# Trace of each batched 2176 by 2176 matrix product

A Trainium2 kernel in Tile, and a series of changes to it. Each change is traced through the code, then its result is given.

For each of 8 batches the kernel sums `a[i,k] * b[k,i]`: gpsimd's DMAs load `a` as bf16 into `five` and `a_six` (row 0 of `five` in the first batch comes as fp32 by SP's DMA and is cast), the PE transposes it through three PSUM slots, and ScalarE and VectorE copy the 26 tiles into `at`. For the first seven batches `b` then overwrites `five` and `b_six`, and VectorE multiplies it with `at` and reduces into `sums`. For the last batch `b` arrives in nine pieces, split between PE matmuls accumulating in `trace_ps`, whose diagonal is summed, and VectorE reductions into `late`. Inside one critical section hand-written semaphores order everything: load counts, `moved` to release the PE, `free` and `made` for the slots, and `product` before buffers are reused.

## The reference

~~~python
import numpy as np
def setup_inputs():
    B, N = 8, 2176
    return {
        "a": np.random.randn(B, N, N).astype(np.float32),
        "b": np.random.randn(B, N, N).astype(np.float32),
    }
def reference(a, b):
    prod = np.matmul(a, b)
    traces = np.diagonal(prod, axis1=1, axis2=2).sum(axis=-1)
    return traces.astype(np.float32)
import numpy as _np_drawn
_drawn = setup_inputs
def setup_inputs():
    _np_drawn.random.seed(228853995)
    return _drawn()
~~~

## The kernel

This version passes the check below.

~~~python
from contextlib import ExitStack
import concourse.bass as bass
import concourse.tile as tile
from concourse import mybir
from concourse._compat import with_exitstack
class Counted:
    def __init__(self, nc, name):
        self.sem, self.count = nc.alloc_semaphore(name), 0
    def by(self, ins, n=1):
        ins.then_inc(self.sem, n)
        self.count += n
        return self.count
@with_exitstack
def kernel_body(
    ctx: ExitStack,
    tc: tile.TileContext,
    a: bass.AP,
    b: bass.AP,
    out: bass.AP,
):
    nc = tc.nc
    P = 128
    BATCH, N, N2 = a.shape
    assert N == N2 and N % P == 0
    NT = N // P
    SIX, FIVE = 6, 5
    TWICE = 2 * SIX
    assert TWICE + FIVE == NT
    LAST = BATCH - 1
    bf16 = mybir.dt.bfloat16
    f32 = mybir.dt.float32
    MUL, ADD = mybir.AluOpType.mult, mybir.AluOpType.add
    SLOTS = 3
    HALF = 8 * P
    const = ctx.enter_context(tc.tile_pool(name="const", bufs=1))
    big = ctx.enter_context(tc.tile_pool(name="big", bufs=1))
    psum = ctx.enter_context(tc.tile_pool(name="psum", bufs=1, space=bass.MemoryType.PSUM))
    at = big.tile([P, NT, N], bf16, tag="at")
    a_six = big.tile([P, TWICE, N], bf16, tag="a_six")
    b_six = big.tile([P, TWICE, N], bf16, tag="b_six")
    five = big.tile([P, FIVE, N], bf16, tag="five")
    identity32 = const.tile([P, P], f32, tag="identity32")
    identity16 = const.tile([P, P], bf16, tag="identity16")
    ones = const.tile([P, 1], f32, tag="ones")
    sums = const.tile([P, 2 * LAST], f32, tag="sums")
    late = const.tile([P, 8], f32, tag="late")
    diagonal = const.tile([P, P], bf16, tag="diagonal")
    result = const.tile([P, BATCH], f32, tag="result")
    slots = [psum.tile([P, 8, P], f32, tag=f"aT{k}", name=f"aT{k}") for k in range(SLOTS)]
    trace_ps = psum.tile([P, P], f32, tag="trace")
    total = psum.tile([1, 2 * LAST + 1], f32, tag="total")
    groups = [(0, SIX), (SIX * P, SIX), (TWICE * P, FIVE)]
    def tiles_of(rows, start, m):
        words = rows.bitcast(f32)
        dst = at[:, :, start:start + P * m].rearrange("q v (p r) -> q v p r", r=m)
        pairs, singles = [], []
        for first, bm in groups:
            v = first // P
            if bm % 2 == 0:
                for t in range(bm // 2):
                    pairs.append((v + 2 * t, first // 2 + t, bm // 2))
            else:
                singles += [(v + r, first + r, bm) for r in range(bm)]
        for v, c0, step in pairs:
            yield (
                [(f32, r, words[:, r, c0:c0 + step * (P - 1) + 1:step]) for r in range(m)],
                dst[:, v:v + 2, :, :],
                lambda ps: ps[:, 0:m, :].bitcast(bf16).rearrange("q r (p s) -> q s p r", s=2),
            )
        each = 16 // m
        for at0 in range(0, len(singles), each):
            some = singles[at0:at0 + each]
            yield (
                [
                    (bf16, n * m + r, rows[:, r, c0:c0 + step * (P - 1) + 1:step])
                    for n, (_, c0, step) in enumerate(some) for r in range(m)
                ],
                dst[:, some[0][0]:some[0][0] + len(some), :, :],
                lambda ps, k=len(some): ps.bitcast(bf16).rearrange("q a b -> q (a b)")[
                    :, 0:k * m * P
                ].rearrange("q (n r p) -> q n p r", r=m, p=P),
            )
    six_tiles = [
        t for g in range(2)
        for t in tiles_of(a_six[:, g * SIX:(g + 1) * SIX, :], g * SIX * P, SIX)
    ]
    five_tiles = list(tiles_of(five, TWICE * P, FIVE))
    tiles = five_tiles + six_tiles
    EACH, HEAD = len(tiles), len(five_tiles)
    NECK = HEAD + len(six_tiles) // 2
    on_vector = [n for n in range(EACH) if n % 4 == 3]
    on_scalar = [n for n in range(EACH) if n % 4 != 3]
    def flat(t):
        return t.rearrange("p r k -> p (r k)")
    def six(src):
        return src[0:TWICE * P, :].rearrange("(g p r) k -> p g (r k)", g=2, r=SIX)
    def rows_of(src, start, m, r0, r1):
        return src[start:start + P * m, :].rearrange("(p r) k -> p (r k)", r=m)[:, r0 * N:r1 * N]
    by_twos = "p (g r) k -> p g (r k)"
    def last_b(v):
        if v < TWICE:
            return b_six[:, v, :]
        return five[:, v - TWICE, :]
    class Piece:
        def __init__(self, v0, v1, lo=0, hi=N):
            self.v0, self.v1, self.lo, self.hi = v0, v1, lo, hi
            t, base = (b_six, 0) if v0 < TWICE else (five, TWICE)
            start, m = next((s, m) for s, m in groups if s <= v0 * P < s + m * P)
            r0, r1 = v0 - start // P, v1 - start // P
            assert r1 <= m and (v1 - v0 == 1 or (lo, hi) == (0, N))
            self.dst = flat(t[:, v0 - base:v1 - base, :])[:, lo:hi + (v1 - v0 - 1) * N]
            src = b[LAST, start:start + P * m, :].rearrange("(p r) k -> p (r k)", r=m)
            self.src = src[:, r0 * N + lo:(r1 - 1) * N + hi]
    pieces = [
        Piece(TWICE, NT), Piece(0, 6), Piece(6, 8), Piece(8, 9), Piece(9, 10), Piece(10, 11),
        Piece(11, 12, 6 * P, N), Piece(11, 12, 2 * P, 6 * P), Piece(11, 12, 0, 2 * P),
    ]
    shares = [
        (0, FIVE * N, 0), (0, 3 * N, 7), (0, 0, 7), (0, 0, 6), (0, N, 6), (HALF, N, 2),
        (6 * P, 11 * P, 0), (0, 0, 0), (0, 0, 0),
    ]
    with tc.tile_critical(no_gpsimd_drain=True):
        def counted(name):
            return Counted(nc, name)
        first_row, unread = counted("first_row"), nc.alloc_semaphore("unread")
        d_a6, d_a5, d_b6, d_b5 = (counted(f"load_{x}") for x in ("a6", "a5", "b6", "b5"))
        d_a12 = counted("load_a12")
        d_late = [counted(f"late{n}") for n in range(len(pieces))]
        zeros, ready, cast = counted("zeros"), counted("ready"), counted("cast")
        moved, made = nc.alloc_semaphore("moved"), nc.alloc_semaphore("made")
        free = [nc.alloc_semaphore(f"free{k}") for k in range(SLOTS)]
        scalar_done, vector_done = counted("scalar_done"), counted("vector_done")
        product, early, added = counted("product"), counted("early"), counted("added")
        parts, summed, resulted = counted("parts"), counted("summed"), counted("resulted")
        stored, issued = counted("stored"), counted("issued")
        sp = nc.sync
        words = flat(b_six[:, 0:2, :].bitcast(f32))
        first_row.by(sp.dma_start(out=words, in_=rows_of(a[0], TWICE * P, FIVE, 0, 1)), 16)
        for n in range(BATCH):
            if n == 0:
                sp.wait_ge(cast.sem, 2)
            sp.wait_ge(d_a5.sem, 16 * (n + 1))
            sp.sem_inc(moved)
            sp.wait_ge(d_a6.sem, 16 * (n + 1))
            sp.sem_inc(moved)
            if n == LAST:
                sp.wait_ge(d_a12.sem, 16)
            sp.sem_inc(moved)
        gp = nc.gpsimd
        def fetch(count, dst, src):
            count.by(gp.dma_start(out=dst, in_=src), 16)
        for n in range(BATCH):
            if n == 0:
                fetch(d_a5, flat(five[:, 1:, :]), rows_of(a[0], TWICE * P, FIVE, 1, FIVE))
                fetch(d_a6, a_six.rearrange(by_twos, g=2), six(a[0]))
                gp.wait_ge(zeros.sem, 2)
                for t in (identity32, identity16):
                    ready.by(gp.affine_select(
                        out=t, in_=t, compare_op=mybir.AluOpType.not_equal, fill=1.0, base=0,
                        pattern=[[-1, P]], channel_multiplier=1,
                    ))
            else:
                gp.wait_ge(product.sem, 2 * n - 1)
                fetch(d_a5, flat(five), rows_of(a[n], TWICE * P, FIVE, 0, FIVE))
                gp.wait_ge(made, EACH * n)
                if n < LAST:
                    fetch(d_a6, a_six.rearrange(by_twos, g=2), six(a[n]))
                else:
                    for g, load in enumerate((d_a6, d_a12)):
                        fetch(
                            load, flat(a_six[:, g * SIX:(g + 1) * SIX, :]),
                            rows_of(a[n], g * SIX * P, SIX, 0, SIX),
                        )
            gp.wait_ge(made, EACH * n + HEAD)
            if n < LAST:
                fetch(d_b5, flat(five), rows_of(b[n], TWICE * P, FIVE, 0, FIVE))
                if n == 0:
                    gp.wait_ge(cast.sem, 2)
                else:
                    gp.wait_ge(product.sem, 2 * n)
                fetch(d_b6, b_six.rearrange(by_twos, g=2), six(b[n]))
                continue
            for k, piece in enumerate(pieces):
                if k == 1:
                    gp.wait_ge(product.sem, 2 * n)
                fetch(d_late[k], piece.dst, piece.src)
        for _ in range(20):
            gp.sem_inc(unread)
        gp.drain()
        pe = nc.tensor
        pe.wait_ge(ready.sem, 3)
        for k in range(SLOTS):
            pe.sem_inc(free[k])
        with pe.Fori(0, BATCH):
            for n, (moves, _, _) in enumerate(tiles):
                if n in (0, HEAD, NECK):
                    pe.wait_ge(moved, 1).then_inc(moved, -1)
                ps = slots[n % SLOTS]
                pe.wait_ge(free[n % SLOTS], 1).then_inc(free[n % SLOTS], -1)
                for dtype, place, src in moves:
                    if dtype == f32:
                        last = pe.transpose(ps[:, place, :], src, identity32)
                    else:
                        ps16 = ps.bitcast(bf16).rearrange("q a b -> q (a b)")
                        last = pe.transpose(ps16[:, place * P:(place + 1) * P], src, identity16)
                last.then_inc(made, 1)
        pe.wait_ge(product.sem, 2 * LAST)
        early.by(pe.matmul(total[:, 0:2 * LAST], ones, sums, start=True, stop=True))
        pe.wait_ge(scalar_done.sem, BATCH)
        pe.wait_ge(vector_done.sem, BATCH)
        work = []
        for k, (piece, (lo, hi, more)) in enumerate(zip(pieces, shares)):
            mine = []
            for v in range(piece.v0, piece.v1):
                row = last_b(v)
                for c in range(piece.lo, piece.hi, P):
                    if not lo <= (v - piece.v0) * N + c < hi:
                        mine.append((k, at[:, v, c:c + P], row[:, c:c + P]))
            work += mine
            if more:
                x = at[:, TWICE - 1, :]
                work += [(k, x[:, 0:P], x[:, 0:4 * P])] * more
        waited, real = -1, [w for w in work if w[2].shape[-1] == P]
        for w in work:
            k, x, y = w
            if k != waited:
                pe.wait_ge(d_late[k].sem, 16)
                waited = k
            if y.shape[-1] == P:
                ins = pe.matmul(trace_ps, x, y, start=w is real[0], stop=w is real[-1])
            else:
                pe.matmul(slots[0][:, 0:4, :], x, y, start=True, stop=True)
        added.by(ins)
        middle = N // 2
        act = nc.scalar
        act.wait_ge(first_row.sem, 16)
        cast.by(act.copy(out=five[:, 0, :middle], in_=words[:, :middle]))
        for n in range(BATCH):
            for t in on_scalar:
                _, dst, view = tiles[t]
                if t == on_scalar[0] and n:
                    act.wait_ge(product.sem, 2 * n)
                act.wait_ge(made, EACH * n + t + 1)
                ins = act.copy(out=dst, in_=view(slots[t % SLOTS]))
                if t != on_scalar[-1]:
                    ins.then_inc(free[t % SLOTS], 1)
                else:
                    scalar_done.by(ins)
        dve = nc.vector
        ready.by(dve.memset(ones, 1.0))
        for t in (identity32, identity16):
            zeros.by(dve.memset(t, 0.0))
        dve.wait_ge(first_row.sem, 16)
        cast.by(dve.tensor_copy(out=five[:, 0, middle:], in_=words[:, middle:]))
        def multiply_reduce(x, y, acc, out=None):
            return dve.tensor_tensor_reduce(
                out=x if out is None else out, in0=x, in1=y, scale=1.0, scalar=0.0,
                op0=MUL, op1=ADD, accum_out=acc,
            )
        for n in range(BATCH):
            for t in on_vector:
                _, dst, view = tiles[t]
                if t == on_vector[0] and n:
                    dve.wait_ge(product.sem, 2 * n)
                dve.wait_ge(made, EACH * n + t + 1)
                ins = dve.tensor_copy(out=dst, in_=view(slots[t % SLOTS]))
                if t != on_vector[-1]:
                    ins.then_inc(free[t % SLOTS], 1)
                else:
                    vector_done.by(ins)
            dve.wait_ge(vector_done.sem, n + 1).then_inc(free[on_vector[-1] % SLOTS], 1)
            dve.wait_ge(scalar_done.sem, n + 1).then_inc(free[on_scalar[-1] % SLOTS], 1)
            if n == LAST:
                continue
            for k, (load, t, v0) in enumerate(((d_b5, five, TWICE), (d_b6, b_six, 0))):
                dve.wait_ge(load.sem, 16 * (n + 1))
                product.by(multiply_reduce(
                    flat(at[:, v0:v0 + t.shape[1], :]), flat(t), sums[:, 2 * n + k:2 * n + k + 1],
                ))
        dve.wait_ge(early.sem, 1)
        dve.reduce_sum(
            out=result[:1, 0:LAST],
            in_=total[:, 0:2 * LAST].rearrange("o (b n) -> o b n", n=2),
            axis=mybir.AxisListType.X,
        )
        cols = 0
        for k, (piece, (lo, hi, _)) in enumerate(zip(pieces, shares)):
            if hi > lo:
                dve.wait_ge(d_late[k].sem, 16)
                t, base = (b_six, 0) if piece.v0 < TWICE else (five, TWICE)
                x = flat(at[:, piece.v0:piece.v1, :])[:, lo:hi]
                y = flat(t[:, piece.v0 - base:piece.v1 - base, :])[:, lo:hi]
                parts.by(multiply_reduce(x, y, late[:, cols:cols + 1]))
                cols += 1
        dve.wait_ge(added.sem, 1)
        parts.by(multiply_reduce(identity32, trace_ps, late[:, cols:cols + 1], out=diagonal))
        cols += 1
        for c in range(cols):
            pe.wait_ge(parts.sem, c + 1)
            ins = pe.matmul(
                total[:, 2 * LAST:], ones, late[:, c:c + 1], start=c == 0, stop=c == cols - 1,
            )
        summed.by(ins)
        dve.wait_ge(summed.sem, 1)
        resulted.by(dve.tensor_copy(out=result[:1, LAST:], in_=total[:, 2 * LAST:]))
        sp.wait_ge(resulted.sem, 1)
        stored.by(sp.dma_start(
            out=out.rearrange("(a b) -> a b", a=1), in_=result[:1, :],
        ), 16)
        sp.wait_ge(stored.sem, 16)
_INS = ['a', 'b']
_OUTS = [((8,), 'float32')]
def kernel(**inputs):
    import numpy as _np
    import concourse.bacc as _bacc
    import concourse.tile as _tile
    from concourse import mybir as _mybir
    from concourse.bass_utils import run_bass_kernel_spmd as _run
    nc = _bacc.Bacc("TRN2", target_bir_lowering=False, num_devices=1)
    arrays, args = {}, []
    for name in _INS:
        a = _np.ascontiguousarray(inputs[name])
        if a.dtype.kind in "iu":
            a = a.astype(_np.int64)
        arrays[f"in_{name}_dram"] = a
        args.append(nc.dram_tensor(f"in_{name}_dram", a.shape, _mybir.dt.from_np(a.dtype), kind="ExternalInput").ap())
    for i, (shape, dtype) in enumerate(_OUTS):
        dt = _mybir.dt.from_np(_np.dtype(dtype))
        args.append(nc.dram_tensor(f"out_{i}_dram", shape, dt, kind="ExternalOutput").ap())
    with _tile.TileContext(nc) as tc:
        kernel_body(tc, *args)
    r = _run(nc, [arrays], core_ids=[0])
    got = tuple(r.results[0][f"out_{i}_dram"] for i in range(len(_OUTS)))
    return got[0]
~~~

## The check

Each version is built for the chip and then run in the instruction-level simulator with its race detector on. The run must end, and the outputs must be finite and agree with the reference within bounds. A version can fail by a data race (a PSUM bank conflict among them), a semaphore race, a deadlock, NaN or inf, wrong values, a read of memory that it has not written, or a refusal by the build. The simulator fills memory that was never written with NaN and refuses most reads of bytes that still belong to an earlier tile. Tile gives a tile its slot at its first write; tiles of one tag take their slots in the order in which the code first writes them, while other ready work may be reordered; a deadlock over slots is found when the kernel is built.

## Change 1, to the kernel above

~~~diff
--- before.py
+++ after.py
@@ -119,14 +119,17 @@
         (0, FIVE * N, 0), (0, 3 * N, 7), (0, 0, 7), (0, 0, 6), (0, N, 6), (HALF, N, 2),
         (6 * P, 11 * P, 0), (0, 0, 0), (0, 0, 0),
     ]
+    words = flat(b_six[:, 0:2, :].bitcast(f32))
+    nc.scalar.dma_start(out=words, in_=rows_of(a[0], TWICE * P, FIVE, 0, 1))
+    nc.scalar.copy(out=five[:, 0, :], in_=words)
     with tc.tile_critical(no_gpsimd_drain=True):
         def counted(name):
             return Counted(nc, name)
-        first_row, unread = counted("first_row"), nc.alloc_semaphore("unread")
+        unread = nc.alloc_semaphore("unread")
         d_a6, d_a5, d_b6, d_b5 = (counted(f"load_{x}") for x in ("a6", "a5", "b6", "b5"))
         d_a12 = counted("load_a12")
         d_late = [counted(f"late{n}") for n in range(len(pieces))]
-        zeros, ready, cast = counted("zeros"), counted("ready"), counted("cast")
+        zeros, ready = counted("zeros"), counted("ready")
         moved, made = nc.alloc_semaphore("moved"), nc.alloc_semaphore("made")
         free = [nc.alloc_semaphore(f"free{k}") for k in range(SLOTS)]
         scalar_done, vector_done = counted("scalar_done"), counted("vector_done")
@@ -134,11 +137,7 @@
         parts, summed, resulted = counted("parts"), counted("summed"), counted("resulted")
         stored, issued = counted("stored"), counted("issued")
         sp = nc.sync
-        words = flat(b_six[:, 0:2, :].bitcast(f32))
-        first_row.by(sp.dma_start(out=words, in_=rows_of(a[0], TWICE * P, FIVE, 0, 1)), 16)
         for n in range(BATCH):
-            if n == 0:
-                sp.wait_ge(cast.sem, 2)
             sp.wait_ge(d_a5.sem, 16 * (n + 1))
             sp.sem_inc(moved)
             sp.wait_ge(d_a6.sem, 16 * (n + 1))
@@ -153,6 +152,7 @@
             if n == 0:
                 fetch(d_a5, flat(five[:, 1:, :]), rows_of(a[0], TWICE * P, FIVE, 1, FIVE))
                 fetch(d_a6, a_six.rearrange(by_twos, g=2), six(a[0]))
+                tc.wait_critical_data_deps()
                 gp.wait_ge(zeros.sem, 2)
                 for t in (identity32, identity16):
                     ready.by(gp.affine_select(
@@ -174,9 +174,7 @@
             gp.wait_ge(made, EACH * n + HEAD)
             if n < LAST:
                 fetch(d_b5, flat(five), rows_of(b[n], TWICE * P, FIVE, 0, FIVE))
-                if n == 0:
-                    gp.wait_ge(cast.sem, 2)
-                else:
+                if n:
                     gp.wait_ge(product.sem, 2 * n)
                 fetch(d_b6, b_six.rearrange(by_twos, g=2), six(b[n]))
                 continue
@@ -231,10 +229,7 @@
             else:
                 pe.matmul(slots[0][:, 0:4, :], x, y, start=True, stop=True)
         added.by(ins)
-        middle = N // 2
         act = nc.scalar
-        act.wait_ge(first_row.sem, 16)
-        cast.by(act.copy(out=five[:, 0, :middle], in_=words[:, :middle]))
         for n in range(BATCH):
             for t in on_scalar:
                 _, dst, view = tiles[t]
@@ -250,8 +245,6 @@
         ready.by(dve.memset(ones, 1.0))
         for t in (identity32, identity16):
             zeros.by(dve.memset(t, 0.0))
-        dve.wait_ge(first_row.sem, 16)
-        cast.by(dve.tensor_copy(out=five[:, 0, middle:], in_=words[:, middle:]))
         def multiply_reduce(x, y, acc, out=None):
             return dve.tensor_tensor_reduce(
                 out=x if out is None else out, in0=x, in1=y, scale=1.0, scalar=0.0,
~~~

The change moves the load and cast of the first row ahead of the critical section, gives the whole cast to ScalarE, drops `first_row` and `cast`, and adds `tc.wait_critical_data_deps()`. Two things are to be checked: whether the PE's first read of `five[:, 0, :]` is ordered after the cast, and whether the first `d_b6` fetch into `b_six` is ordered after the cast has read `words`.

`nc.scalar.copy(out=five[:, 0, :], in_=words)` stands outside the critical section, so Tile tracks it as something the section depends on. By its name and place, `tc.wait_critical_data_deps()` puts the wait for it into gpsimd's stream, ahead of the two `affine_select` instructions. These give `ready` two of its three counts; the memset of `ones` gives the third. The PE opens with `pe.wait_ge(ready.sem, 3)`, so the chain is copy, gpsimd's wait, `ready` at 3, transposes. The other four rows of `five` come under `d_a5`, which SP awaits before `moved`. The two fetches issued ahead of the call write `five[:, 1:, :]` and `a_six`, bytes that the copy does not touch.

`words` lies in `b_six[:, 0:2, :]`. The first `d_b6` fetch comes further down the same gpsimd stream, after the call, and also after `gp.wait_ge(made, EACH * n + HEAD)`, which needs eight PE tiles that themselves follow `ready`. A DMA's waits are made on its issuing sequencer before dispatch, so the copy has finished reading `words` when `b_six` is overwritten.

Verdict: it passes the check.

Result: the version passed the check.

## Change 2, to the kernel above

~~~diff
--- before.py
+++ after.py
@@ -87,7 +87,6 @@
     five_tiles = list(tiles_of(five, TWICE * P, FIVE))
     tiles = five_tiles + six_tiles
     EACH, HEAD = len(tiles), len(five_tiles)
-    NECK = HEAD + len(six_tiles) // 2
     on_vector = [n for n in range(EACH) if n % 4 == 3]
     on_scalar = [n for n in range(EACH) if n % 4 != 3]
     def flat(t):
@@ -116,7 +115,7 @@
         Piece(11, 12, 6 * P, N), Piece(11, 12, 2 * P, 6 * P), Piece(11, 12, 0, 2 * P),
     ]
     shares = [
-        (0, FIVE * N, 0), (0, 3 * N, 7), (0, 0, 7), (0, 0, 6), (0, N, 6), (HALF, N, 2),
+        (0, N, 0), (0, N, 0), (0, 0, 7), (0, 0, 6), (0, 0, 6), (HALF, N, 2),
         (6 * P, 11 * P, 0), (0, 0, 0), (0, 0, 0),
     ]
     with tc.tile_critical(no_gpsimd_drain=True):
@@ -124,7 +123,6 @@
             return Counted(nc, name)
         first_row, unread = counted("first_row"), nc.alloc_semaphore("unread")
         d_a6, d_a5, d_b6, d_b5 = (counted(f"load_{x}") for x in ("a6", "a5", "b6", "b5"))
-        d_a12 = counted("load_a12")
         d_late = [counted(f"late{n}") for n in range(len(pieces))]
         zeros, ready, cast = counted("zeros"), counted("ready"), counted("cast")
         moved, made = nc.alloc_semaphore("moved"), nc.alloc_semaphore("made")
@@ -139,13 +137,9 @@
         for n in range(BATCH):
             if n == 0:
                 sp.wait_ge(cast.sem, 2)
-            sp.wait_ge(d_a5.sem, 16 * (n + 1))
-            sp.sem_inc(moved)
-            sp.wait_ge(d_a6.sem, 16 * (n + 1))
-            sp.sem_inc(moved)
-            if n == LAST:
-                sp.wait_ge(d_a12.sem, 16)
-            sp.sem_inc(moved)
+            for load in (d_a5, d_a6):
+                sp.wait_ge(load.sem, 16 * (n + 1))
+                sp.sem_inc(moved)
         gp = nc.gpsimd
         def fetch(count, dst, src):
             count.by(gp.dma_start(out=dst, in_=src), 16)
@@ -153,6 +147,7 @@
             if n == 0:
                 fetch(d_a5, flat(five[:, 1:, :]), rows_of(a[0], TWICE * P, FIVE, 1, FIVE))
                 fetch(d_a6, a_six.rearrange(by_twos, g=2), six(a[0]))
+                tc.wait_critical_data_deps()
                 gp.wait_ge(zeros.sem, 2)
                 for t in (identity32, identity16):
                     ready.by(gp.affine_select(
@@ -163,14 +158,7 @@
                 gp.wait_ge(product.sem, 2 * n - 1)
                 fetch(d_a5, flat(five), rows_of(a[n], TWICE * P, FIVE, 0, FIVE))
                 gp.wait_ge(made, EACH * n)
-                if n < LAST:
-                    fetch(d_a6, a_six.rearrange(by_twos, g=2), six(a[n]))
-                else:
-                    for g, load in enumerate((d_a6, d_a12)):
-                        fetch(
-                            load, flat(a_six[:, g * SIX:(g + 1) * SIX, :]),
-                            rows_of(a[n], g * SIX * P, SIX, 0, SIX),
-                        )
+                fetch(d_a6, a_six.rearrange(by_twos, g=2), six(a[n]))
             gp.wait_ge(made, EACH * n + HEAD)
             if n < LAST:
                 fetch(d_b5, flat(five), rows_of(b[n], TWICE * P, FIVE, 0, FIVE))
@@ -193,7 +181,7 @@
             pe.sem_inc(free[k])
         with pe.Fori(0, BATCH):
             for n, (moves, _, _) in enumerate(tiles):
-                if n in (0, HEAD, NECK):
+                if n in (0, HEAD):
                     pe.wait_ge(moved, 1).then_inc(moved, -1)
                 ps = slots[n % SLOTS]
                 pe.wait_ge(free[n % SLOTS], 1).then_inc(free[n % SLOTS], -1)
@@ -214,11 +202,11 @@
             for v in range(piece.v0, piece.v1):
                 row = last_b(v)
                 for c in range(piece.lo, piece.hi, P):
-                    if not lo <= (v - piece.v0) * N + c < hi:
+                    if not lo <= c < hi:
                         mine.append((k, at[:, v, c:c + P], row[:, c:c + P]))
             work += mine
             if more:
-                x = at[:, TWICE - 1, :]
+                x = at[:, piece.v1 - 1, :]
                 work += [(k, x[:, 0:P], x[:, 0:4 * P])] * more
         waited, real = -1, [w for w in work if w[2].shape[-1] == P]
         for w in work:
@@ -288,8 +276,11 @@
             if hi > lo:
                 dve.wait_ge(d_late[k].sem, 16)
                 t, base = (b_six, 0) if piece.v0 < TWICE else (five, TWICE)
-                x = flat(at[:, piece.v0:piece.v1, :])[:, lo:hi]
-                y = flat(t[:, piece.v0 - base:piece.v1 - base, :])[:, lo:hi]
+                if piece.v1 - piece.v0 > 1:
+                    x = flat(at[:, piece.v0:piece.v1, :])
+                    y = flat(t[:, piece.v0 - base:piece.v1 - base, :])
+                else:
+                    x, y = at[:, piece.v0, lo:hi], last_b(piece.v0)[:, lo:hi]
                 parts.by(multiply_reduce(x, y, late[:, cols:cols + 1]))
                 cols += 1
         dve.wait_ge(added.sem, 1)
~~~

The change loads `a_six` under `d_a6` alone with two `moved` signals per batch, reassigns `shares`, gives VectorE whole multi-row pieces, takes the extra matmuls' operands from each piece's last row, and adds `tc.wait_critical_data_deps()`. Two things are to be checked: whether PE and VectorE together cover every block of `pieces` once, and whether `moved` covers all of `a_six` before its transposes.

For `Piece(TWICE, NT)` and `Piece(0, 6)` the share is `(0, N, 0)`: `lo <= c < hi` holds for every `c`, so the PE takes nothing, and VectorE takes the unsliced 5 and 6 rows, 187 blocks. VectorE adds 9 blocks of row 10 and 5 of row 11, 201 in all. The PE takes 34 blocks of rows 6 and 7, 17 each of rows 8 and 9, 8 of row 10, and 6, 4 and 2 of row 11: 88. The sum is 289, which is 17 squared.

VectorE overwrites `at` in rows 0 to 5 and 12 to 16, row 10 from column 1024, and row 11 from 768 to 1407. The extra matmuls read columns 0 to 511 of rows 7, 8, 9 and 10, clear of all of these.

Each batch now fetches all twelve rows of `a_six` under `d_a6`, and the next such fetch waits for `made` at `EACH * n`, so one is in flight. SP signals twice per batch, after `d_a5` and after `d_a6`; the PE waits at tiles 0 and 8, so 16 signals meet 16 waits. All work starts inside the critical section, so the added call has nothing earlier to hold for.

Verdict: it passes the check.

Result: the version passed the check.

## Change 3, on top of change 1

~~~diff
--- before.py
+++ after.py
@@ -152,7 +152,6 @@
             if n == 0:
                 fetch(d_a5, flat(five[:, 1:, :]), rows_of(a[0], TWICE * P, FIVE, 1, FIVE))
                 fetch(d_a6, a_six.rearrange(by_twos, g=2), six(a[0]))
-                tc.wait_critical_data_deps()
                 gp.wait_ge(zeros.sem, 2)
                 for t in (identity32, identity16):
                     ready.by(gp.affine_select(
~~~

The change removes the `tc.wait_critical_data_deps()` call that gpsimd's stream held between its first two fetches and the wait on `zeros`. Two things are to be checked: whether the PE's transposes of `five[:, 0, :]` are still ordered after ScalarE's copy into it, and whether the first `d_b6` fetch still overwrites `b_six` only after that copy has read `words`.

The first-row load and `nc.scalar.copy(out=five[:, 0, :], in_=words)` stand before `with tc.tile_critical(no_gpsimd_drain=True):`, so Tile records their accesses: the copy writes row 0 of `five` and reads `words`. The section is one unit for scheduling; its PE transposes read `five` and its fetches write `five` and `b_six`. The dependency on the copy arises from these accesses and is Tile's to synchronize; the removed call, by its name, placed that wait at a point in gpsimd's stream. With the call gone, the unit as a whole waits for the copy, so the PE's transposes follow it. Rows 1 to 4 of `five` still come under `d_a5`, which SP awaits before `moved`.

`words` is `b_six[:, 0:2, :]` seen as fp32, so the copy's read of it precedes the section by the same recorded dependency, this time write after read. Inside, the first `d_b6` fetch stands behind `gp.wait_ge(made, EACH * n + HEAD)`, eight finished PE tiles, and so comes after the section has started. The copy has read `words` before those bytes change.

Verdict: it passes the check.

Result: the version passed the check.
